# Decode attention over the cached values: pages regrouped by four sequences, the head pick and transpose reworked, and the third modulation moved to PSUM bank 7

A Trainium2 kernel in raw Bass, reviewed for correctness before it was run.

## The reference

~~~python
import jax, jax.numpy as jnp
from jax import lax
import numpy as np
D_MODEL = 1024
BATCH = 1
SEQ = 256
DEPTH = 1
DEC_BATCH = 8
DEC_SEQ = 1
PAST_LEN = 1024
PAGE_SIZE = 128
H_A = 8
DH_A = 64
Q_BLOCK = 128
FORGET_BIAS = 7.0
H_B = 4
DK_B = 64
DV_B = 128
GLA_RANK = 16
GLA_TAU = 16.0
GLA_CHUNK = 64
N_EXPERTS = 32
TOP_K = 4
D_FF = 1024
SWIGLU_LIMIT = 7.0
SWIGLU_ALPHA = 1.702
MOE_BLOCK = 128
RMS_EPS = 1e-6
W_A = H_A * DH_A
WK_B = H_B * DK_B
WV_B = H_B * DV_B
IN_SIZES = (W_A, W_A, W_A, H_A, WK_B, WK_B, WV_B, WV_B, GLA_RANK, D_MODEL, D_MODEL)
D_IN = sum(IN_SIZES)
kernel_name = "fox_gla_parallel_moe_adaln_step"
def rmsnorm(x, g):
    xf = x.astype(jnp.float32)
    y = xf * lax.rsqrt(jnp.mean(xf * xf, axis=-1, keepdims=True) + RMS_EPS)
    return (y * g.astype(jnp.float32)).astype(x.dtype)
def split_cols(z, sizes):
    idx = np.cumsum(np.array(sizes))[:-1].tolist()
    return jnp.split(z, idx, axis=-1)
def fox_attention(q, k, v, cq, ck, q_pos, k_pos):
    B, T, H, Dh = q.shape
    qbs = Q_BLOCK if T % Q_BLOCK == 0 else T
    nb = T // qbs
    scale = Dh ** -0.5
    q_blocks = q.reshape(B, nb, qbs, H, Dh).transpose(1, 0, 2, 3, 4)
    cq_blocks = cq.astype(jnp.float32).reshape(B, nb, qbs, H).transpose(1, 0, 3, 2)
    pos_blocks = q_pos.reshape(nb, qbs)
    ck_t = jnp.swapaxes(ck.astype(jnp.float32), 1, 2)
    def one_block(args):
        qi, cqi, pi = args
        s = jnp.einsum('bqhd,bshd->bhqs', qi, k).astype(jnp.float32) * scale
        s = s + cqi[..., :, None] - ck_t[..., None, :]
        causal = k_pos[None, :] <= pi[:, None]
        s = jnp.where(causal, s, -jnp.inf)
        p = jax.nn.softmax(s, axis=-1)
        return jnp.einsum('bhqs,bshd->bqhd', p.astype(v.dtype), v)
    o = lax.map(one_block, (q_blocks, cq_blocks, pos_blocks))
    return o.transpose(1, 0, 2, 3, 4).reshape(B, T, H, Dh)
def gla_recurrence(q, k, v, log_a, s0):
    B, T, H, K = q.shape
    V = v.shape[-1]
    C = GLA_CHUNK if T % GLA_CHUNK == 0 else T
    n = T // C
    def chunks(z):
        return z.reshape(B, n, C, H, z.shape[-1]).transpose(1, 0, 3, 2, 4).astype(jnp.float32)
    tril = jnp.tril(jnp.ones((C, C), dtype=bool))
    def step(S, inp):
        qc, kc, vc, ac = inp
        b = jnp.cumsum(ac, axis=2)
        diff = b[:, :, :, None, :] - b[:, :, None, :, :]
        decay = jnp.exp(jnp.where(tril[:, :, None], diff, -jnp.inf))
        A = jnp.einsum('bhtk,bhsk,bhtsk->bhts', qc, kc, decay)
        o = jnp.einsum('bhts,bhsv->bhtv', A, vc) + jnp.einsum('bhtk,bhkv->bhtv', qc * jnp.exp(b), S)
        b_last = b[:, :, -1, :]
        S_new = jnp.exp(b_last)[..., None] * S + jnp.einsum(
            'bhsk,bhsv->bhkv', kc * jnp.exp(b_last[:, :, None, :] - b), vc)
        return S_new, o
    S_fin, o = lax.scan(step, s0.astype(jnp.float32), (chunks(q), chunks(k), chunks(v), chunks(log_a)))
    o = o.transpose(1, 0, 3, 2, 4).reshape(B, T, H, V)
    return o, S_fin
def expert_ffn(xb, w_gu, b_gu, w_d, b_d):
    gu = xb @ w_gu + b_gu
    gate, up = jnp.split(gu, 2, axis=-1)
    gate = jnp.minimum(gate, SWIGLU_LIMIT)
    up = jnp.clip(up, -SWIGLU_LIMIT, SWIGLU_LIMIT)
    glu = gate * jax.nn.sigmoid(SWIGLU_ALPHA * gate)
    return ((up + 1) * glu) @ w_d + b_d
def moe(h, w_router, b_router, w_gu, b_gu, w_d, b_d):
    lead = h.shape[:-1]
    D = h.shape[-1]
    x = h.reshape(-1, D)
    N = x.shape[0]
    NK = N * TOP_K
    logits = (x @ w_router).astype(jnp.float32) + b_router.astype(jnp.float32)
    top_v, top_e = lax.top_k(logits, TOP_K)
    gates = jax.nn.softmax(top_v, axis=-1)
    flat_e = top_e.reshape(-1).astype(jnp.int32)
    order = jnp.argsort(flat_e)
    sorted_e = flat_e[order]
    counts = jnp.bincount(flat_e, length=N_EXPERTS).astype(jnp.int32)
    padded = (counts + MOE_BLOCK - 1) // MOE_BLOCK * MOE_BLOCK
    pad_end = jnp.cumsum(padded).astype(jnp.int32)
    pad_start = pad_end - padded
    grp_start = jnp.cumsum(counts).astype(jnp.int32) - counts
    rank = jnp.arange(NK, dtype=jnp.int32) - grp_start[sorted_e]
    dest_sorted = (pad_start[sorted_e] + rank).astype(jnp.int32)
    dest = jnp.zeros((NK,), jnp.int32).at[order].set(dest_sorted)
    n_blocks = -(-(NK + N_EXPERTS * (MOE_BLOCK - 1)) // MOE_BLOCK)
    R = n_blocks * MOE_BLOCK
    row_tok = jnp.zeros((R,), jnp.int32).at[dest].set(jnp.arange(NK, dtype=jnp.int32) // TOP_K)
    block_start = jnp.arange(n_blocks, dtype=jnp.int32) * MOE_BLOCK
    block_e = jnp.minimum(jnp.searchsorted(pad_end, block_start, side='right'), N_EXPERTS - 1)
    x_rows = x[row_tok].reshape(n_blocks, MOE_BLOCK, D)
    def run_block(args):
        xb, e = args
        return expert_ffn(xb, w_gu[e], b_gu[e], w_d[e], b_d[e])
    y_rows = lax.map(run_block, (x_rows, block_e)).reshape(R, D)
    y_sel = y_rows[dest].reshape(N, TOP_K, D)
    y = jnp.einsum('nk,nkd->nd', gates.astype(y_sel.dtype), y_sel)
    return y.reshape(*lead, D)
def decoder_layer(x, c, past, lw):
    (g_mix, g_ffn, w_ada, b_ada, w_in, b_f, w_alpha, b_alpha, g_gla,
     w_branch, w_o, w_router, b_router, w_gu, b_gu, w_d, b_d) = lw
    B, T, _ = x.shape
    mod = (jax.nn.silu(c) @ w_ada + b_ada)[:, None, :]
    sh1, sc1, gt1, sh2, sc2, gt2 = jnp.split(mod, 6, axis=-1)
    h = rmsnorm(x, g_mix) * (1 + sc1) + sh1
    qa, ka, va, fa, qb, kb, vb, rb, alr, ga, gb = split_cols(h @ w_in, IN_SIZES)
    qa = qa.reshape(B, T, H_A, DH_A)
    ka = ka.reshape(B, T, H_A, DH_A)
    va = va.reshape(B, T, H_A, DH_A)
    logf = jax.nn.log_sigmoid((fa + b_f).astype(jnp.float32))
    cum_new = jnp.cumsum(logf, axis=1)
    if past is None:
        pos = jnp.arange(T, dtype=jnp.int32)
        o_a = fox_attention(qa, ka, va, cum_new, cum_new, pos, pos)
        s0 = jnp.zeros((B, H_B, DK_B, DV_B), jnp.float32)
    else:
        k_past, v_past, logf_past, s0 = past
        P = k_past.shape[1]
        lp = logf_past.astype(jnp.float32)
        suffix = lax.cumsum(lp, axis=1, reverse=True) - lp
        ck = jnp.concatenate([-suffix, cum_new], axis=1)
        k_all = jnp.concatenate([k_past.astype(ka.dtype), ka], axis=1)
        v_all = jnp.concatenate([v_past.astype(va.dtype), va], axis=1)
        q_pos = P + jnp.arange(T, dtype=jnp.int32)
        k_pos = jnp.arange(P + T, dtype=jnp.int32)
        o_a = fox_attention(qa, k_all, v_all, cum_new, ck, q_pos, k_pos)
    log_a = jax.nn.log_sigmoid((alr @ w_alpha + b_alpha).astype(jnp.float32)) / GLA_TAU
    o_b, s_new = gla_recurrence((qb * DK_B ** -0.5).reshape(B, T, H_B, DK_B),
                                kb.reshape(B, T, H_B, DK_B),
                                vb.reshape(B, T, H_B, DV_B),
                                log_a.reshape(B, T, H_B, DK_B), s0)
    o_b = rmsnorm(o_b.astype(x.dtype), g_gla.reshape(H_B, DV_B))
    o_b = o_b.reshape(B, T, WV_B) * jax.nn.silu(rb)
    y_a = o_a.reshape(B, T, W_A) @ w_branch[:W_A]
    y_b = o_b @ w_branch[W_A:]
    mixed = (jax.nn.sigmoid(ga) * y_a + jax.nn.sigmoid(gb) * y_b) @ w_o
    x = x + gt1 * mixed
    h2 = rmsnorm(x, g_ffn) * (1 + sc2) + sh2
    x = x + gt2 * moe(h2, w_router, b_router, w_gu, b_gu, w_d, b_d)
    return x, ka, va, logf, s_new
def setup_inputs(seed: int = 0) -> dict:
    key = jax.random.key(seed)
    ks = jax.random.split(key, 40)
    n_pages = PAST_LEN // PAGE_SIZE
    n_phys = (DEC_BATCH * n_pages * 5) // 4
    f32 = jnp.float32
    def nrm(k, shape, scale):
        return jax.random.normal(k, shape, f32) * scale
    L = DEPTH
    d = D_MODEL
    inputs = {
        "x_prompt": nrm(ks[0], (BATCH, SEQ, d), 1.0),
        "x_sample": nrm(ks[1], (DEC_BATCH, DEC_SEQ, d), 1.0),
        "c_prompt": nrm(ks[2], (BATCH, d), 1.0),
        "c_sample": nrm(ks[3], (DEC_BATCH, d), 1.0),
        "cache_k": nrm(ks[4], (L, n_phys, PAGE_SIZE, H_A, DH_A), 1.0),
        "cache_v": nrm(ks[5], (L, n_phys, PAGE_SIZE, H_A, DH_A), 1.0),
        "cache_logf": jax.nn.log_sigmoid(FORGET_BIAS + nrm(ks[6], (L, n_phys, PAGE_SIZE, H_A), 1.0)),
        "state_gla": nrm(ks[7], (L, DEC_BATCH, H_B, DK_B, DV_B), 0.5),
        "page_table": jax.random.permutation(ks[8], n_phys)[:DEC_BATCH * n_pages]
                          .reshape(DEC_BATCH, n_pages).astype(jnp.int32),
        "g_mix": 1.0 + nrm(ks[9], (L, d), 0.01),
        "g_ffn": 1.0 + nrm(ks[10], (L, d), 0.01),
        "g_final": 1.0 + nrm(ks[11], (d,), 0.01),
        "w_ada": nrm(ks[12], (L, d, 6 * d), 0.5 * d ** -0.5),
        "b_ada": nrm(ks[13], (L, 6 * d), 0.01),
        "w_in": nrm(ks[14], (L, d, D_IN), d ** -0.5),
        "b_f": FORGET_BIAS + nrm(ks[15], (L, H_A), 0.5),
        "w_alpha": nrm(ks[16], (L, GLA_RANK, WK_B), GLA_RANK ** -0.5),
        "b_alpha": nrm(ks[17], (L, WK_B), 0.5),
        "g_gla": 1.0 + nrm(ks[18], (L, WV_B), 0.01),
        "w_branch": nrm(ks[19], (L, W_A + WV_B, d), W_A ** -0.5),
        "w_o": nrm(ks[20], (L, d, d), d ** -0.5),
        "w_router": nrm(ks[21], (L, d, N_EXPERTS), d ** -0.5),
        "b_router": nrm(ks[22], (L, N_EXPERTS), 0.01),
        "w_gu": nrm(ks[23], (L, N_EXPERTS, d, 2 * D_FF), d ** -0.5),
        "b_gu": nrm(ks[24], (L, N_EXPERTS, 2 * D_FF), 0.01),
        "w_d": nrm(ks[25], (L, N_EXPERTS, D_FF, d), D_FF ** -0.5),
        "b_d": nrm(ks[26], (L, N_EXPERTS, d), 0.01),
    }
    return inputs
def reference(x_prompt, x_sample, c_prompt, c_sample, cache_k, cache_v, cache_logf, state_gla,
              page_table, g_mix, g_ffn, g_final, w_ada, b_ada, w_in, b_f, w_alpha, b_alpha, g_gla,
              w_branch, w_o, w_router, b_router, w_gu, b_gu, w_d, b_d):
    n_pages = PAST_LEN // PAGE_SIZE
    db = x_sample.shape[0]
    xp = x_prompt
    xs = x_sample
    kp_l, vp_l, fp_l, sp_l = [], [], [], []
    ks_l, vs_l, fs_l, ss_l = [], [], [], []
    for layer in range(DEPTH):
        lw = (g_mix[layer], g_ffn[layer], w_ada[layer], b_ada[layer], w_in[layer], b_f[layer],
              w_alpha[layer], b_alpha[layer], g_gla[layer], w_branch[layer], w_o[layer],
              w_router[layer], b_router[layer], w_gu[layer], b_gu[layer], w_d[layer], b_d[layer])
        xp, kp, vp, fp, sp = decoder_layer(xp, c_prompt, None, lw)
        k_past = cache_k[layer][page_table].reshape(db, n_pages * PAGE_SIZE, H_A, DH_A)
        v_past = cache_v[layer][page_table].reshape(db, n_pages * PAGE_SIZE, H_A, DH_A)
        f_past = cache_logf[layer][page_table].reshape(db, n_pages * PAGE_SIZE, H_A)
        xs, ksm, vsm, fsm, ssm = decoder_layer(xs, c_sample, (k_past, v_past, f_past, state_gla[layer]), lw)
        kp_l.append(kp); vp_l.append(vp); fp_l.append(fp); sp_l.append(sp)
        ks_l.append(ksm); vs_l.append(vsm); fs_l.append(fsm); ss_l.append(ssm)
    y_prompt = rmsnorm(xp, g_final)
    y_sample = rmsnorm(xs, g_final)
    k_prompt = jnp.stack(kp_l, axis=0)
    v_prompt = jnp.stack(vp_l, axis=0)
    logf_prompt = jnp.stack(fp_l, axis=0)
    gla_prompt = jnp.stack(sp_l, axis=0)
    k_sample = jnp.stack(ks_l, axis=0)
    v_sample = jnp.stack(vs_l, axis=0)
    logf_sample = jnp.stack(fs_l, axis=0)
    gla_sample = jnp.stack(ss_l, axis=0)
    return (y_prompt, y_sample, k_prompt, v_prompt, logf_prompt, gla_prompt,
            k_sample, v_sample, logf_sample, gla_sample)
_drawn_inputs = setup_inputs
def setup_inputs(seed=0):
    import zlib
    import numpy as np
    out = dict(_drawn_inputs(seed))
    spreads = {}
    factors = {'cache_k': 6.706,
     'cache_v': 5.467,
     'cache_logf': 200.0,
     'g_mix': 3.969,
     'g_ffn': 13.88,
     'g_final': 187.055,
     'g_gla': 30.05,
     'b_router': 24.821,
     'b_gu': 100.561,
     'b_d': 200.0}
    for name, (base, spread) in spreads.items():
        noise = np.random.default_rng([zlib.crc32(name.encode()), seed]).standard_normal(out[name].shape)
        drawn = base * np.exp(spread * noise) if base else spread * noise
        out[name] = __import__('jax').numpy.asarray(drawn.astype(out[name].dtype))
    for name, factor in factors.items():
        out[name] = (out[name] * factor).astype(out[name].dtype)
    return out
~~~

## The kernel before

This version passed the check below.

Parts that the change does not touch are left out, as marked.

~~~python
from contextlib import ExitStack
import concourse.bass as bass
import numpy as np
from concourse import mybir
F32 = mybir.dt.float32
I32 = mybir.dt.int32
U32 = mybir.dt.uint32
ALU = mybir.AluOpType
ACT = mybir.ActivationFunctionType
AX_X = mybir.AxisListType.X
P = 128
D = 1024
KT = D // P
TP = 256
NS = 8
T = TP + NS
HA, DH = 8, 64
WA = HA * DH
HB, DK, DV = 4, 64, 128
CH = 64
NCH = TP // CH
PAGES, PAGE, N_PHYS = 8, 128, 80
NE, TOPK, FF = 32, 4, 1024
CAP = 64
PCAP = CAP - NS
QUADS = NE // 4
PAIRS = NE // 2
MAX_ROUNDS = -(-TP // PCAP)
EPS = 1e-6
LIMIT, ALPHA = 7.0, 1.702
SCALE = DH ** -0.5
TAU = 16.0
NEG = -1e30
EXP_CLAMP = 80.0
QA, KA, VA, FA = 0, 512, 1024, 1536
QB, KB, VB = 1544, 1800, 2056
RB, ALR, GA, GB = 2568, 3080, 3096, 4120
TOK_TILES = [(0, 128), (128, 128), (256, 8)]
ITEMS = (["ada0", "ada1", "ada2", "ada3", "qa", "ka", "va", "fqk", "K0", "K1", "vb", "K2", "K3", "rb"]
# ... lines 40 to 42 left out
WIN = {"qa": (QA, 512), "ka": (KA, 512), "va": (VA, 512), "fqk": (FA, 520), "vb": (VB, 512),
       "rb": (RB, 528), "ga0": (GA, 512), "ga1": (GA + 512, 512), "gb0": (GB, 512), "gb1": (GB + 512, 512)}
SLOTS = 6
SLOT = 528 * KT
EXPERT_SLOTS = [(len(ITEMS) + s) % SLOTS for s in range(SLOTS)]
VEC_ROWS = {"b_ada": (0, 48), "g_mix": (48, 8), "g_ffn": (56, 8), "g_final": (64, 8), "g_gla": (72, 4),
            "b_alpha": (76, 2)}
N_VEC = 78
N_SMALL = 800
def decoder_step(nc, x_prompt, x_sample, c_prompt, c_sample, cache_k, cache_v, cache_logf, state_gla,
# ... lines 53 to 56 left out
    with ExitStack() as ctx:
        def sb(name, shape, dt=F32):
            return ctx.enter_context(nc.sbuf_tensor(name, shape, dt))
        def sem(name):
            return ctx.enter_context(nc.semaphore(name))
        ps = ctx.enter_context(nc.psum_tensor("ps", [P, 8, 512], F32))
# ... lines 63 to 92 left out
        def part(base, rows, off, *dims):
# ... lines 94 to 97 left out
            if len(dims) == 3:
                return ap.rearrange("p (a b c) -> p a b c", b=dims[1], c=dims[2])
            return ap
        ALLP = slice(0, P)
        qT = part(zone, ALLP, 0, 4, T)
# ... lines 103 to 109 left out
        gbT = part(zone, ALLP, 8448, KT, T)
        past_lf = part(zone, ALLP, 1056, HA * NS, PAGES)
        past_suffix = part(zone, ALLP, 1568, HA * NS, PAGES)
        mod_rows = part(zone, ALLP, 4224, 512)
        vec_rows = part(zone, slice(0, N_VEC), 0, P)
        k_new_rows, v_new_rows = k_tok[0:NS, 2, :], k_tok[32:32 + NS, 2, :]
# ... lines 116 to 123 left out
        e_b = part(zone, ALLP, 8912, 2 * NCH, CH)
        q_rows = part(zone, slice(0, NS), 9936, WA)
        qe = part(zone, ALLP, 9424, 2, 2 * NCH, CH)
        masked = tok[:, 0, :].rearrange("p (n c) -> p n c", n=2)
        kd_tok = tok[0:CH, 0, :].rearrange("p (i c k) -> p i c k", i=2, c=NCH)
        vb_tok = tok[0:CH, 1:3, :].rearrange("p a (c v) -> p (a c) v", v=HB * DV)
        c_rows = hT[0:9, :, :].rearrange("p a b -> p (a b)")[:, 0:D]
        junk = hT[:, :, :].rearrange("p a b -> p (a b)")[:, D + 64:2 * D + 64]
        rstd_diag = attn[:, 0, :].rearrange("p (t c) -> p t c", t=3)
        al_nabs = part(zone, ALLP, 8400, 2, T)
        ob_sq = part(zone, ALLP, 1056, 4, T)
        ob_rs = part(zone, ALLP, 0, 4, T)
        obT = k_tok[:, :, :].rearrange("p a b -> p (a b)")[:, 0:4 * T].rearrange("p (h t) -> p h t", h=4)
        attn_flat = attn[:, :, :].rearrange("p a b -> p (a b)")
        A_T = attn_flat[0:CH, 0:1024].rearrange("p (i f c t) -> p i f (c t)", i=2, f=2, c=NCH)
        vb_rows = attn_flat[0:NS, 1024:1536]
        o_rows = vb_rows
        lf_rows = gla_S[0:NS * PAGES, :, :, :].rearrange("p a b c -> p (a b c)")
        acc = part(zone, ALLP, 0, KT, T)
        xg = part(zone, ALLP, 2112, KT, 4, CAP)
        gate_v = part(zone, ALLP, 4160, FF)
        hid = part(zone, ALLP, 5184, FF)
        b_gu_rows = part(zone, ALLP, 6208, 2 * FF)
        pick = part(zone, ALLP, 8256, 2, 4, PCAP)
        put = part(zone, ALLP, 8704, 3, 4, CAP)
        putT = part(zone, ALLP, 9472, 2, T)
        place = part(zone, ALLP, 10000, 3, NE)
        gates = part(zone, ALLP, 10096, 3, NE)
        w_r = part(zone, ALLP, 10192, KT, NE)
        k_flat = k_tok[:, :, :].rearrange("p a b -> p (a b)")
        b_d_sb = k_flat[0:NE, 0:D]
        gatesT = k_flat[0:NE, D:D + T]
# ... lines 156 to 159 left out
        ye_tok = [v_tok[:, :, :].rearrange("p a b -> p (a b)"), gla_S[:, :, :, :].rearrange("p a b c -> p (a b c)")]
        expert_row = dec_scores[:, :, :].rearrange("p a b -> p (a b)")[:, 0:4 * CAP].rearrange("p (e c) -> p e c", c=CAP)
        at = [0]
        def tiny(rows, *dims):
            off = at[0]
            at[0] += int(np.prod(dims))
            assert at[0] <= N_SMALL, at[0]
            return part(small, slice(0, rows), off, *dims)
        ssq = tiny(P, 3)
        rstd = tiny(P, 3)
        row_max = tiny(P, 16)
        row_sum = tiny(P, 16)
        row_inv = tiny(P, 16)
        b_last = tiny(P, 2 * NCH)
        la_new = tiny(P, 2, NS)
        qb_new = tiny(P, 2, NS, 2)
        qk_new = tiny(P, HA, NS)
        s_new = tiny(P, HA, NS)
        f_diag = tiny(NS, HA, NS)
        f_new = tiny(P, HA, NS)
        dec_max = tiny(P, HA * NS)
        dec_top = tiny(P, HA * NS)
        dec_diag = tiny(HA * NS, HA * NS)
        dec_inv = tiny(P, HA, NS)
        o_new = tiny(P, 4, NS)
        dec_m = tiny(HA * NS, 1)
        head_of_row = tiny(P, HA)
        to_row = tiny(P, NS, NS)
        logits = part(attn_flat, ALLP, 1024, 3, NE)
        rest = part(attn_flat, ALLP, 1120, 3, NE)
        chosen = part(attn_flat, ALLP, 1216, 3, NE)
        top8 = part(attn_flat, ALLP, 1312, 3, 8)
        keys8 = part(attn_flat, ALLP, 1336, 3, 8)
        b_r = part(attn_flat, ALLP, 1360, NE)
        rounds_f = tiny(P, 2)
        rounds_i = sb("rounds_i", [1, 1], I32)
        row_t = attn_flat[:, 384:384 + T]
        landed = [sem(f"landed{s}") for s in range(SLOTS)]
        items_used = sem("items_used")
        keys_used = sem("keys_used")
        vector_full, vector_free = sem("vector_full"), sem("vector_free")
        scalar_full, scalar_free = sem("scalar_full"), sem("scalar_free")
        query_full, query_free = sem("query_full"), sem("query_free")
        vstep, astep, gstep = sem("vstep"), sem("astep"), sem("gstep")
        named = {}
        def sig(name):
            if name not in named:
                named[name] = sem("s_" + name)
            return named[name]
        v_index, a_index, q_index = {}, {}, {}
        freed = {}
        slot_count = [0] * SLOTS
        landing = {}
        for n, item in enumerate(ITEMS):
            s = n % SLOTS
            slot_count[s] += 16 * (PAGES if item[0] == "K" else PAGES // 2 if item[0] == "V" else 1)
            landing[item] = (s, slot_count[s])
        def slot_ap(item):
            return ring[:, landing[item][0], :]
        def arrived(eng, item):
            eng.wait_ge(landed[landing[item][0]], landing[item][1])
        def gate_up_done(n, first):
            return n * 12 + (8 if first else 4)
        def down_done(n, last):
            return n * 12 + (12 if last else 20)
        def expert_load(kind, i, n, edge):
            at_ = (i if edge else i - 4) if kind == "gu" else (8 + i if edge else 16 + i)
            slot = EXPERT_SLOTS[at_ % SLOTS]
            return n * 12 + at_, slot, (n * 2 + (at_ // SLOTS + 1)) * 16 + slot_count[slot]
        def load_pages(eng, item, half, done):
            b, slot = int(item[1:]), landing[item][0]
            rows = (cache_k if item[0] == "K" else cache_v)[0].rearrange("n s h d -> n s (h d)")
            order = range(half * PAGES // 2, (half + 1) * PAGES // 2)
            pages = [eng.value_load(pages_row[0:1, b * PAGES + j:b * PAGES + j + 1], min_val=0, max_val=N_PHYS - 1)
                     for j in order]
            for j, page in zip(order, pages):
                eng.dma_start(ring[:, slot, j * WA:(j + 1) * WA],
                              rows[bass.ds(page, 1), :, :].rearrange("a s c -> (a s) c")).then_inc(done, 16)
        block = ctx.enter_context(nc.Block())
        @block.tensor
        def _(pe):
            def vector_bank():
                n = len(v_index)
                if n >= 3:
                    pe.wait_ge(vector_free, n - 2)
                return ps[:, 2 + n % 3, :]
            def vector_filled(ins, name):
                ins.then_inc(vector_full, 1)
                v_index[name] = len(v_index) + 1
            def scalar_bank():
                n = len(a_index)
                if n >= 2:
                    pe.wait_ge(scalar_free, n - 1)
                return ps[:, n % 2, :]
            def scalar_filled(ins, name):
                ins.then_inc(scalar_full, 1)
# ... lines 256 to 260 left out
            used = [0]
            def release(ins, item):
                ins.then_inc(items_used, 1)
                used[0] += 1
                freed[item] = (items_used, used[0])
            def transpose(out, in_):
                n = in_.shape[0]
                return pe.transpose(out, in_, ident[0:n, 0:n])
            pe.wait_ge(sig("ones"), 1)
            pe.wait_ge(sig("ident"), 1)
# ... lines 271 to 281 left out
                for t, (t0, tn) in enumerate(TOK_TILES):
                    ins = transpose(bank[:, t0:t0 + tn], tok[0:tn, t, k * P:(k + 1) * P])
                vector_filled(ins, f"xT{k}")
            def modulate(first, bank, n_parts):
                for n in n_parts:
                    item = f"ada{first + n}"
                    arrived(pe, item)
                    w = slot_ap(item)[:, 0:4096].rearrange("p (k c) -> p k c", k=2)
                    for kk in range(2):
                        for q in range(4):
                            ins = pe.matmul(bank[32 * q:32 * q + 32, :], cT[:, 2 * n + kk, :],
                                            w[:, kk, q * 512:(q + 1) * 512], start=(n == 0 and kk == 0),
                                            stop=(n == 3 and kk == 1), skip_group_check=True)
                    if n < 3:
                        release(ins, item)
                    elif first == 4:
                        ins.then_inc(sig("mod1_full"), 1)
                        freed[item] = (sig("mod1_full"), 1)
                    else:
                        vector_filled(ins, f"mod{first // 4}")
                        freed[item] = (vector_full, len(v_index))
            def turn_modulation(n):
                if n == 1:
                    pe.wait_ge(sig("mod1_rows"), 1)
                else:
                    from_vector(f"mod{n}")
                bank = vector_bank()
                for j in range(4):
                    ins = transpose(bank[:, j * P:(j + 1) * P], mod_rows[:, j * P:(j + 1) * P])
                vector_filled(ins, f"modT{n}")
            from_vector("cT")
            pe.wait_ge(sig("rstd_diag"), 1)
            bank = vector_bank()
            for t, (t0, tn) in enumerate(TOK_TILES):
                ins = pe.matmul(bank[:, t0:t0 + tn], ones[0:tn, :], rstd_diag[0:tn, t, 0:tn],
                                start=True, stop=True)
            vector_filled(ins, "rstd")
            modulate(0, vector_bank(), range(4))
            turn_modulation(0)
            def project(item, col, width, name, last=False, free=True):
                w = slot_ap(item)[:, 0:WIN[item][1] * KT].rearrange("p (k c) -> p k c", k=KT)
                c0 = col - WIN[item][0]
                to_vector = name == "fa"
                bank = vector_bank() if to_vector else scalar_bank()
                for k in range(KT):
                    if name == "q0":
# ... lines 328 to 330 left out
                if to_vector:
                    vector_filled(ins, name)
                else:
                    scalar_filled(ins, name)
                if last:
                    freed[item] = (scalar_full, len(a_index))
            def query_rows(b):
                if b >= 2:
# ... lines 339 to 341 left out
                ins.then_inc(query_full, 1)
            arrived(pe, "qa")
            for i in range(4):
                project("qa", QA + i * P, P, f"q{i}", last=(i == 3))
            arrived(pe, "ka")
            project("ka", KA, P, "k0")
            bank = vector_bank()
# ... lines 349 to 369 left out
            project("fqk", QB, P, "qb0")
            pe.wait_ge(sig("neg_cum"), 1)
            bank = vector_bank()
            for t, (t0, tn) in enumerate(TOK_TILES):
# ... lines 374 to 502 left out
            def gate_tile():
                item, m = gate_tiles.pop(0)
                if m == 0:
                    arrived(pe, item)
                project(item, WIN[item][0] + m * P, P, f"{item}_{m}", last=(m == 3))
            gate_tile()
            turn_modulation(1)
            gate_tile()
            from_vector("vb_rows")
            for b in range(NS):
                if b in (3, 6):
                    gate_tile()
                bank = vector_bank()
                vector_filled(pe.matmul(bank[:, :], ident[0:NS, b:b + 1].to_broadcast([NS, P]), vb_rows,
                                        start=True, stop=True), f"v_row{b}")
            gate_tile()
            from_vector("v_row7")
            state = slot_ap("state")[:, 0:NS * 2 * DV].rearrange("p (b i v) -> p b i v", b=NS, i=2)
            bank = vector_bank()
            out = bank[:, 0:64].rearrange("p (i f b) -> p i f b", i=2, f=2, b=16)[:, :, :, 0:NS]
# ... lines 523 to 526 left out
            vector_filled(ins, "ob_new")
            freed["state"] = (vector_full, len(v_index))
            gate_tile()
            pe.wait_ge(sig("ob_sq"), 1)
            for h in range(HB):
                bank = vector_bank()
                vector_filled(pe.matmul(bank[:, 0:T], ones[:, :], ob_sq[:, h, :], start=True, stop=True),
                              f"ob_ss{h}")
            pe.wait_ge(sig("dec_max"), 1)
            bank = vector_bank()
            vector_filled(transpose(bank[0:64, 0:P], dec_max), "dec_maxT")
            gate_tile()
            pe.wait_ge(sig("dec_diag"), 1)
            bank = vector_bank()
            vector_filled(pe.matmul(bank[:, 0:64], ones[0:64, :], dec_diag, start=True, stop=True), "dec_top")
            gate_tile()
            pe.wait_ge(sig("dec_probs"), 1)
            bank = vector_bank()
            vector_filled(pe.matmul(bank[:, :], ones[:, :], dec_scores[:, :, :].rearrange("p a b -> p (a b)"),
                                    start=True, stop=True), "dec_sums")
            pe.wait_ge(sig("values_cleared"), 1)
            def cached_values(b):
                arrived(pe, f"V{b}")
                pe.wait_ge(sig(f"second_half_V{b}"), 16 * (PAGES // 2))
                if b >= 2:
                    pe.wait_ge(sig("masked"), b - 1)
                v = slot_ap(f"V{b}")[:, 0:PAGES * WA].rearrange("p (j c) -> p j c", j=PAGES)
                for j in range(PAGES):
                    row = 32 * (j % 4)
                    ins = pe.matmul(ps[row:row + HA, 5 + b % 2, :], dec_scores[:, b:HA * NS:NS, j], v[:, j, :],
                                    start=(j < 4), stop=(j >= 4), skip_group_check=True)
                release(ins, f"V{b}")
            def sum_values(b):
                pe.wait_ge(sig("masked"), b + 1)
                pe.matmul(ps[0:NS, 7, :], to_row[:, b, :], masked[:, b % 2, :], start=(b == 0),
                          stop=(b == NS - 1)).then_inc(sig("values_summed"), 1)
            for b in range(NS):
                cached_values(b)
                if b:
                    sum_values(b - 1)
                for _ in range({0: 1, 1: 3, 2: 4}.get(b, 0)):
                    gate_tile()
            sum_values(NS - 1)
            modulate(8, vector_bank(), range(4))
            pe.wait_ge(sig("o_rows"), 1)
            bank = vector_bank()
            for i in range(4):
                ins = transpose(bank[:, i * NS:(i + 1) * NS], o_rows[:, i * P:(i + 1) * P])
            vector_filled(ins, "o_past")
            arrived(pe, "wb0")
            arrived(pe, "wb1")
            pe.wait_ge(sig("oT"), 1)
            wb = [slot_ap(f"wb{n}")[:, 0:4096].rearrange("p (k c) -> p k c", k=4) for n in range(2)]
            for m in range(KT):
                for n, src in enumerate((oT[:, :, :], obT)):
                    bank = vector_bank()
                    for k in range(4):
                        ins = pe.matmul(bank[:, 0:T], wb[n][:, k, m * P:(m + 1) * P], src[:, k, :],
                                        start=(k == 0), stop=(k == 3))
                    vector_filled(ins, f"y{n}_{m}")
                if m == 0:
                    turn_modulation(2)
            freed["wb0"] = freed["wb1"] = (vector_full, len(v_index))
            pe.wait_ge(sig("mixed"), 1)
            arrived(pe, "wo0")
            arrived(pe, "wo1")
            wo = [slot_ap(f"wo{n}")[:, 0:4096].rearrange("p (k c) -> p k c", k=4) for n in range(2)]
            for m in range(KT):
                bank = vector_bank()
# ... lines 596 to 598 left out
                vector_filled(ins, f"out{m}")
            freed["wo0"] = freed["wo1"] = (vector_full, len(v_index))
            def sum_squares(name, ready):
                bank = vector_bank()
# ... lines 603 to 661 left out
            def expert_slot(kind, i, n, edge):
                _, slot, value = expert_load(kind, i, n, edge)
                pe.wait_ge(landed[slot], value)
                return ring[:, slot, :]
            def gate_up(q, par, edge, cold):
# ... lines 667 to 676 left out
                for s in range(4):
# ... lines 678 to 681 left out
                    for kk in range(2):
                        k = 2 * s + kk
                        for c in range(4):
                            for j in range(2):
# ... lines 686 to 688 left out
                                if kk == 1 and c == 3:
                                    ins.then_inc(sig("slots_used"), 1)
            def turn_hidden(q, par, cold, first):
                pe.wait_ge(sig("hid_ready"), q * 2 + (par + 1))
                for g in range(2):
# ... lines 694 to 725 left out
            def combine(q, last):
                pe.wait_ge(sig("ye_ready"), q * 2 + 2)
                pe.wait_ge(sig("read"), q * 10 + 10)
                for m in range(KT):
# ... lines 730 to 736 left out
                    ins.then_inc(sig("summed"), 1)
            def quad(q, first, last, cold):
                gate_up(q, 0, first, cold)
                if not first:
# ... lines 741 to 782 left out
        def _(act):
            def dma(out, in_, name):
                act.dma_start(out, in_).then_inc(sig(name), 16)
            def row(vec, n):
                return vec[0].rearrange("(r p) -> r p", p=P)[0:n, :]
            dma(c_rows[0:1, :], c_prompt, "c_rows")
# ... lines 789 to 925 left out
            def take_output(q, par, last):
# ... lines 927 to 929 left out
                ins.then_inc(sig("ye_ready"), 1)
            def quad(q, first, last):
                sigmoid(q, 0)
                if not first:
# ... lines 934 to 952 left out
            act.wait_ge(sig("rounds"), 1)
            rounds = act.value_load(rounds_i[0:1, 0:1], min_val=1, max_val=MAX_ROUNDS)
            with act.If(rounds > 1):
                with act.Fori(1, rounds) as rnd:
# ... lines 957 to 962 left out
        def _(dve):
# ... lines 964 to 968 left out
            def take(name):
                dve.wait_ge(vector_full, v_index[name])
                return ps[:, 2 + (v_index[name] - 1) % 3, :]
            def give(ins, name, then_read=False):
                ins.then_inc(vector_free, 1)
                if then_read:
                    dve.wait_ge(vector_free, v_index[name])
            V = nc.vector
            vec = {name: vecT[:, r0:r0 + n] for name, (r0, n) in VEC_ROWS.items()}
            def across(ap, n):
                return ap.unsqueeze(2).to_broadcast([ap.shape[0], ap.shape[1], n])
            V.memset(ssq, 1.0).then_inc(sig("ssq_ones"), 1)
            V.memset(qk_new, 0.0)
            V.memset(qb_new, 0.0)
            V.memset(vecT[:, :], 0.0)
            V.memset(cT[:, :, :], 0.0)
            V.memset(to_row, 0.0)
            chain(V.memset(neg_cum[:, :], 0.0))
            V.memset(to_row.rearrange("p a b -> p (a b)")[:, 0:NS * NS:NS + 1], 1.0)
            give(V.tensor_copy(vecT[:, :], take("vectors")[:, 0:N_VEC]), "vectors")
            give(V.tensor_copy(cT[:, :, 0:9], take("cT")[:, 0:9 * KT].rearrange("p (k c) -> p k c", c=9)), "cT")
            for k in range(KT):
                give(V.tensor_copy(xT[:, k, :], take(f"xT{k}")[:, 0:T]), f"xT{k}")
            dve.wait_ge(sig("ssq"), 3)
            V.tensor_scalar(rstd, ssq, 1.0 / D, EPS, ALU.mult, ALU.add).then_inc(sig("x_var"), 1)
            dve.wait_ge(sig("x_rms"), 1)
            chain(V.reciprocal(rstd, rstd))
            dve.wait_ge(sig("ident"), 1)
            V.tensor_reduce(head_of_row, ident[:, :].rearrange("p (q h) -> p h q", h=32)[:, 0:HA, :], AX_X, ALU.add)
            for t in range(3):
                ins = V.tensor_scalar(rstd_diag[:, t, :], ident[:, :], rstd[:, t:t + 1], None, ALU.mult)
            ins.then_inc(sig("rstd_diag"), 1)
            def modulation_rows(n):
                give(V.tensor_copy(mod_rows, take(f"mod{n}")), f"mod{n}")
            def modulation(n):
                bank = take(f"modT{n}")
                b = vec["b_ada"][:, 16 * n:16 * n + 16].rearrange("p (q j) -> p q j", j=4)
                give(V.tensor_tensor(modT[:, 16 * n:16 * n + 16, :].rearrange("p (q j) c -> p q j c", j=4),
                                     bank.rearrange("p (j q c) -> p q j c", j=4, q=4)[:, :, :, 0:9],
                                     b.unsqueeze(3).to_broadcast([P, 4, 4, 9]), ALU.add),
                     f"modT{n}", then_read=True)
            def normed(gain, shift, g, scale, done):
                V.scalar_tensor_tensor(out=gain[:, :, :], in0=modT[:, scale:scale + KT, :], scalar=1.0,
# ... lines 1012 to 1016 left out
                for k in range(KT + 1):
# ... lines 1018 to 1021 left out
                    if k:
                        dve.wait_ge(sig(done + "_scaled"), k)
                        V.tensor_scalar(hT[:, k - 1, 0:TP], hT[:, k - 1, 0:TP], modT[:, shift + k - 1, 0:1], None,
                                        ALU.add).then_inc(sig(done), 1)
            give(V.tensor_copy(row_t, take("rstd")[:, 0:T]), "rstd", then_read=True)
            modulation_rows(0)
            modulation(0)
            normed(gain1, 0, "g_mix", KT, "hT")
# ... lines 1030 to 1071 left out
            V.tensor_tensor(f_diag, across(ident[0:HA, 0:HA], NS),
                            fT[:, TP:T].unsqueeze(1).to_broadcast([HA, HA, NS]), ALU.mult)\
                .then_inc(sig("neg_cum"), 1)
            bank = take("f_tok")
            V.tensor_copy(f_tok[:, 0:2, :], bank[:, 0:2 * HA].rearrange("p (t h) -> p t h", h=HA))
# ... lines 1077 to 1184 left out
            for h in range(HB):
                give(V.tensor_copy(obT[:, h, 0:TP], take(f"ob{h}")[:, 0:TP]), f"ob{h}")
            dve.wait_ge(sig("mod1_full"), 1)
            V.tensor_copy(mod_rows, ps[:, 7, :]).then_inc(sig("mod1_rows"), 1)
            give(V.tensor_copy(past_suffix, take("page_sums")[:, :].rearrange("p (a j) -> p a j", j=PAGES)),
                 "page_sums", then_read=True)
# ... lines 1191 to 1222 left out
            give(V.tensor_copy(obT[:, :, TP:T], bank[:, 0:64].rearrange("p (h b) -> p h b", h=4)[:, :, 0:NS]),
                 "ob_new", then_read=True)
            V.tensor_tensor(ob_sq, obT, obT, ALU.mult).then_inc(sig("ob_sq"), 1)
            for h in range(HB):
                give(V.tensor_scalar(ob_rs[:, h, :], take(f"ob_ss{h}")[:, 0:T], 1.0 / DV, EPS, ALU.mult, ALU.add),
                     f"ob_ss{h}", then_read=(h == HB - 1))
            bank = take("dec_maxT")
            give(V.tensor_reduce(dec_m, bank[0:64, 0:P], AX_X, ALU.max), "dec_maxT", then_read=True)
            V.tensor_scalar(dec_diag, ident[0:64, 0:64], dec_m, None, ALU.mult).then_inc(sig("dec_diag"), 1)
            give(V.tensor_copy(dec_top, take("dec_top")[:, 0:64]), "dec_top", then_read=True)
            V.tensor_tensor(ds_, ds_, dec_top.unsqueeze(2).to_broadcast([P, HA * NS, PAGES]), ALU.subtract)
            V.tensor_tensor(s_new, s_new, dec_top.rearrange("p (h b) -> p h b", b=NS), ALU.subtract)\
                .then_inc(sig("dec_shift"), 1)
# ... lines 1236 to 1240 left out
                                             in1=rbT[:, h, :], op0=ALU.mult, op1=ALU.mult)
            ins.then_inc(sig("gla_done"), 1)
            bank = take("dec_sums")
            dve.wait_ge(sig("dec_probs"), 1)
            inv = dec_inv.rearrange("p h b -> p (h b)")
            give(V.tensor_reduce(inv, bank[:, :].rearrange("p (a j) -> p a j", j=PAGES), AX_X, ALU.add), "dec_sums",
                 then_read=True)
            chain(V.tensor_tensor(inv, inv, s_new.rearrange("p h b -> p (h b)"), ALU.add))
            chain(V.reciprocal(inv, inv))
            p_new = s_new.rearrange("p (i f) b -> p i f b", f=2)
            inv4 = dec_inv.rearrange("p (i f) b -> p i f b", f=2)
            for f in range(2):
                half = slice(64 * f, 64 * f + 64)
                ins = V.tensor_tensor(o_new[half, :, :], vT[half, :, TP:T], p_new[half, :, f, :], ALU.mult)
            chain(ins)
            for b in range(NS):
                dve.wait_ge(*freed[f"V{b}"])
                V.tensor_tensor(masked[:, b % 2, :].rearrange("p (h d) -> p h d", h=HA),
                                ps[:, 5 + b % 2, :].rearrange("p (h d) -> p h d", h=HA),
                                across(head_of_row, DH), ALU.mult).then_inc(sig("masked"), 1)
            dve.wait_ge(sig("values_summed"), NS)
            V.tensor_copy(o_rows, ps[0:NS, 7, :]).then_inc(sig("o_rows"), 1)
            modulation_rows(2)
            o_past = take("o_past")[:, 0:4 * NS].rearrange("p (i b) -> p i b", b=NS)
            give(V.tensor_tensor(o_new, o_new, o_past, ALU.add), "o_past", then_read=True)
            for f in range(2):
                half = slice(64 * f, 64 * f + 64)
                ins = V.tensor_tensor(oT[half, :, TP:T], o_new[half, :, :], inv4[half, :, f, :], ALU.mult)
            ins.then_inc(sig("oT"), 1)
            dve.wait_ge(scalar_free, a_index["gb1_3"])
            for m in range(KT):
                give(V.tensor_tensor(hT[:, m, :], take(f"y0_{m}")[:, 0:T], gaT[:, m, :], ALU.mult), f"y0_{m}")
                give(V.tensor_tensor(gbT[:, m, :], take(f"y1_{m}")[:, 0:T], gbT[:, m, :], ALU.mult), f"y1_{m}",
                     then_read=True)
                ins = V.tensor_tensor(hT[:, m, :], hT[:, m, :], gbT[:, m, :], ALU.add)
                if m == 0:
                    modulation(2)
            ins.then_inc(sig("mixed"), 1)
            for m in range(KT):
                branch, gate, tmp = take(f"out{m}")[:, 0:T], 16 + m, o_new[:, m % 4, :]
                V.tensor_tensor(tmp, branch[:, TP:T], modT[:, gate, 1:9], ALU.mult)
                give(V.scalar_tensor_tensor(out=xT[:, m, 0:TP], in0=branch[:, 0:TP], scalar=modT[:, gate, 0:1],
                                            in1=xT[:, m, 0:TP], op0=ALU.mult, op1=ALU.add), f"out{m}",
                     then_read=True)
                V.tensor_tensor(xT[:, m, TP:T], xT[:, m, TP:T], tmp, ALU.add).then_inc(sig("x1"), 1)
            def rms_row(name, rms_ready):
                give(V.tensor_scalar(row_t, take(name)[:, 0:T], 1.0 / D, EPS, ALU.mult, ALU.add), name,
                     then_read=True)
                dve.wait_ge(sig(rms_ready), 1)
                chain(V.reciprocal(row_t, row_t))
# ... lines 1291 to 1298 left out
            for t, (t0, tn) in enumerate(TOK_TILES):
                ins = V.tensor_tensor(logits[0:tn, t, :], bank[0:tn, t * NE:(t + 1) * NE], b_r[0:tn, :], ALU.add)
            give(ins, "logits", then_read=True)
            for t in range(3):
                ins = V.max(out=top8[:, t, :], in_=logits[:, t, :])
# ... lines 1304 to 1330 left out
            def set_put(q, qq):
# ... lines 1332 to 1336 left out
                V.tensor_tensor(put[0:NS, 2, :, PCAP:CAP], ident[0:NS, 0:NS].unsqueeze(1).to_broadcast([NS, 4, NS]),
                                gates[0:NS, 2, bass.ds(qq * 4, 4)].unsqueeze(2).to_broadcast([NS, 4, NS]), ALU.mult)\
                    .then_inc(sig("put_ready"), 1)
            def swiglu(q, par, first):
                n = q * 2 + par
                dve.wait_ge(sig("slots_used"), gate_up_done(n, first))
                V.tensor_scalar(gate_v, ps[:, 0:2, :].rearrange("p a b -> p (a b)"),
                                LIMIT, None, ALU.min).then_inc(sig("gate_ready"), 1)
# ... lines 1345 to 1352 left out
            def add_quad(q):
                for m in range(KT):
                    dve.wait_ge(sig("summed"), q * KT + (KT + m + 1))
                    V.tensor_tensor(acc[:, m, :], acc[:, m, :], ps[:, 6 + m % 2, 0:T], ALU.add)\
                        .then_inc(sig("added"), 1)
            def quad(q, qq, first, last, cold):
                swiglu(q, 0, first)
                set_put(q, qq)
# ... lines 1361 to 1423 left out
        def _(sp):
# ... lines 1425 to 1427 left out
            def load(item):
                n = ITEMS.index(item)
                if n >= SLOTS:
                    before_ = ITEMS[n - SLOTS]
                    sp.wait_ge(*freed[before_])
                    if before_ == "state":
                        sp.wait_ge(sig("state_stored"), 16)
# ... lines 1435 to 1448 left out
                elif item[0] in "KV":
                    b = int(item[1:])
                    if not loaded_pages[0]:
                        sp.wait_ge(sig("pages"), 32)
                        loaded_pages[0] = True
                    for half in range(2 if item[0] == "K" else 1):
# ... lines 1455 to 1485 left out
            def load_expert(kind, n, pair, edge, phase_one=False):
                for i in range(8 if kind == "gu" else 4):
                    number, slot, _ = expert_load(kind, i, n, edge)
                    if phase_one and number < SLOTS:
                        sp.wait_ge(*freed[ITEMS[len(ITEMS) - SLOTS + number]])
                    else:
                        sp.wait_ge(sig("slots_used"), number + (1 - SLOTS))
# ... lines 1493 to 1497 left out
                    sp.dma_start(ring[:, slot, 0:4096].rearrange("p (k c) -> p k c", k=k),
                                 src.rearrange("e p k c -> (e p) k c")).then_inc(landed[slot], 16)
            def load_round(rnd):
                n, phase_one = rnd * PAIRS, isinstance(rnd, int)
# ... lines 1502 to 1525 left out
        def _(pool):
# ... lines 1527 to 1543 left out
            nc.gpsimd.iota(slots_iota[:, :], pattern=[[1, PCAP]], base=0, channel_multiplier=0,
                           allow_small_or_imprecise_dtypes=True).then_inc(sig("tri"), 1)
            pool.wait_ge(sig("pages"), 32)
            nc.gpsimd.indirect_dma_start(
                out=lf_rows, out_offset=None, in_=cache_logf[0].rearrange("n s h -> n (s h)"),
# ... lines 1549 to 1553 left out
            def load_values(item):
                pool.wait_ge(*freed[ITEMS[ITEMS.index(item) - SLOTS]])
                load_pages(pool, item, 1, sig(f"second_half_{item}"))
            for b in (0, 1):
# ... lines 1558 to 1574 left out
_INS = ["x_prompt", "x_sample", "c_prompt", "c_sample", "cache_k", "cache_v", "cache_logf", "state_gla",
        "page_table", "g_mix", "g_ffn", "g_final", "w_ada", "b_ada", "w_in", "b_f", "w_alpha", "b_alpha",
        "g_gla", "w_branch", "w_o", "w_router", "b_router", "w_gu", "b_gu", "w_d", "b_d"]
_OUTS = [(1, TP, D), (NS, 1, D), (1, 1, TP, HA, DH), (1, 1, TP, HA, DH), (1, 1, TP, HA), (1, 1, HB, DK, DV),
         (1, NS, 1, HA, DH), (1, NS, 1, HA, DH), (1, NS, 1, HA), (1, NS, HB, DK, DV)]
def kernel(**inputs):
# ... lines 1581 to 1584 left out
    for name in _INS:
        a = np.ascontiguousarray(inputs[name])
        arrays[f"in_{name}"] = a
        args.append(nc.dram_tensor(f"in_{name}", a.shape, mybir.dt.from_np(a.dtype), kind="ExternalInput").ap())
    for i, shape in enumerate(_OUTS):
        args.append(nc.dram_tensor(f"out_{i}", shape, F32, kind="ExternalOutput").ap())
# ... lines 1591 to 1594 left out
~~~

## The change

Each value item now carries two pages of four sequences instead of eight pages of one, so the four row quadrants of a PSUM bank hold four sequences and accumulate over four items. One masking product, one set of four transposes and one reduce then serve a whole group, which replaces eight maskings and the `to_row` matmuls. The third modulation accumulates in bank 7, like the second, so that it can overlap the end of the attention. The constants, memsets and semaphores of the old row sum are dropped.

~~~diff
--- before.py
+++ after.py
@@ -136,9 +136,8 @@
         obT = k_tok[:, :, :].rearrange("p a b -> p (a b)")[:, 0:4 * T].rearrange("p (h t) -> p h t", h=4)
         attn_flat = attn[:, :, :].rearrange("p a b -> p (a b)")
         A_T = attn_flat[0:CH, 0:1024].rearrange("p (i f c t) -> p i f (c t)", i=2, f=2, c=NCH)
         vb_rows = attn_flat[0:NS, 1024:1536]
-        o_rows = vb_rows
         lf_rows = gla_S[0:NS * PAGES, :, :, :].rearrange("p a b c -> p (a b c)")
         acc = part(zone, ALLP, 0, KT, T)
         xg = part(zone, ALLP, 2112, KT, 4, CAP)
         gate_v = part(zone, ALLP, 4160, FF)
@@ -183,9 +182,9 @@
         dec_inv = tiny(P, HA, NS)
         o_new = tiny(P, 4, NS)
         dec_m = tiny(HA * NS, 1)
         head_of_row = tiny(P, HA)
-        to_row = tiny(P, NS, NS)
+        o_past = tiny(P, 4, NS)
         logits = part(attn_flat, ALLP, 1024, 3, NE)
         rest = part(attn_flat, ALLP, 1120, 3, NE)
         chosen = part(attn_flat, ALLP, 1216, 3, NE)
         top8 = part(attn_flat, ALLP, 1312, 3, 8)
@@ -225,14 +224,17 @@
         def expert_load(kind, i, n, edge):
             at_ = (i if edge else i - 4) if kind == "gu" else (8 + i if edge else 16 + i)
             slot = EXPERT_SLOTS[at_ % SLOTS]
             return n * 12 + at_, slot, (n * 2 + (at_ // SLOTS + 1)) * 16 + slot_count[slot]
+        def page_of(item, n):
+            i = int(item[1:])
+            return (i, n) if item[0] == "K" else (4 * (i // 4) + n % 4, 2 * (i % 4) + n // 4)
         def load_pages(eng, item, half, done):
-            b, slot = int(item[1:]), landing[item][0]
+            slot = landing[item][0]
             rows = (cache_k if item[0] == "K" else cache_v)[0].rearrange("n s h d -> n s (h d)")
             order = range(half * PAGES // 2, (half + 1) * PAGES // 2)
-            pages = [eng.value_load(pages_row[0:1, b * PAGES + j:b * PAGES + j + 1], min_val=0, max_val=N_PHYS - 1)
-                     for j in order]
+            at_ = [b * PAGES + j for b, j in (page_of(item, n) for n in order)]
+            pages = [eng.value_load(pages_row[0:1, a:a + 1], min_val=0, max_val=N_PHYS - 1) for a in at_]
             for j, page in zip(order, pages):
                 eng.dma_start(ring[:, slot, j * WA:(j + 1) * WA],
                               rows[bass.ds(page, 1), :, :].rearrange("a s c -> (a s) c")).then_inc(done, 16)
         block = ctx.enter_context(nc.Block())
@@ -293,17 +295,17 @@
                                             w[:, kk, q * 512:(q + 1) * 512], start=(n == 0 and kk == 0),
                                             stop=(n == 3 and kk == 1), skip_group_check=True)
                     if n < 3:
                         release(ins, item)
-                    elif first == 4:
-                        ins.then_inc(sig("mod1_full"), 1)
-                        freed[item] = (sig("mod1_full"), 1)
+                    elif first:
+                        ins.then_inc(sig(f"mod{first // 4}_full"), 1)
+                        freed[item] = (sig(f"mod{first // 4}_full"), 1)
                     else:
                         vector_filled(ins, f"mod{first // 4}")
                         freed[item] = (vector_full, len(v_index))
             def turn_modulation(n):
-                if n == 1:
-                    pe.wait_ge(sig("mod1_rows"), 1)
+                if n:
+                    pe.wait_ge(sig(f"mod{n}_rows"), 1)
                 else:
                     from_vector(f"mod{n}")
                 bank = vector_bank()
                 for j in range(4):
@@ -544,36 +546,36 @@
             bank = vector_bank()
             vector_filled(pe.matmul(bank[:, :], ones[:, :], dec_scores[:, :, :].rearrange("p a b -> p (a b)"),
                                     start=True, stop=True), "dec_sums")
             pe.wait_ge(sig("values_cleared"), 1)
-            def cached_values(b):
-                arrived(pe, f"V{b}")
-                pe.wait_ge(sig(f"second_half_V{b}"), 16 * (PAGES // 2))
-                if b >= 2:
-                    pe.wait_ge(sig("masked"), b - 1)
-                v = slot_ap(f"V{b}")[:, 0:PAGES * WA].rearrange("p (j c) -> p j c", j=PAGES)
-                for j in range(PAGES):
-                    row = 32 * (j % 4)
-                    ins = pe.matmul(ps[row:row + HA, 5 + b % 2, :], dec_scores[:, b:HA * NS:NS, j], v[:, j, :],
-                                    start=(j < 4), stop=(j >= 4), skip_group_check=True)
-                release(ins, f"V{b}")
-            def sum_values(b):
-                pe.wait_ge(sig("masked"), b + 1)
-                pe.matmul(ps[0:NS, 7, :], to_row[:, b, :], masked[:, b % 2, :], start=(b == 0),
-                          stop=(b == NS - 1)).then_inc(sig("values_summed"), 1)
-            for b in range(NS):
-                cached_values(b)
-                if b:
-                    sum_values(b - 1)
-                for _ in range({0: 1, 1: 3, 2: 4}.get(b, 0)):
+            def cached_values(i):
+                item, group = f"V{i}", i // 4
+                arrived(pe, item)
+                pe.wait_ge(sig(f"second_half_{item}"), 16 * (PAGES // 2))
+                v = slot_ap(item)[:, 0:PAGES * WA].rearrange("p (j c) -> p j c", j=PAGES)
+                for n in range(PAGES):
+                    b, j = page_of(item, n)
+                    row = 32 * (b % 4)
+                    ins = pe.matmul(ps[row:row + HA, 5 + group, :], dec_scores[:, b:HA * NS:NS, j], v[:, n, :],
+                                    start=(j == 0), stop=(j == PAGES - 1), skip_group_check=True)
+                release(ins, item)
+            def turn_values(group):
+                pe.wait_ge(sig("masked"), group + 1)
+                bank = vector_bank()
+                for i in range(4):
+                    ins = transpose(bank[:, i * P:(i + 1) * P], masked[:, group, i * P:(i + 1) * P])
+                vector_filled(ins, f"o_past{group}")
+            for i in range(NS):
+                cached_values(i)
+                if i == 5:
+                    turn_values(0)
+                for _ in range({0: 1, 1: 3, 2: 4}.get(i, 0)):
                     gate_tile()
-            sum_values(NS - 1)
-            modulate(8, vector_bank(), range(4))
-            pe.wait_ge(sig("o_rows"), 1)
-            bank = vector_bank()
-            for i in range(4):
-                ins = transpose(bank[:, i * NS:(i + 1) * NS], o_rows[:, i * P:(i + 1) * P])
-            vector_filled(ins, "o_past")
+            mod2_bank = ps[:, 7, :]
+            pe.wait_ge(sig("mod1_rows"), 1)
+            modulate(8, mod2_bank, [0])
+            turn_values(1)
+            modulate(8, mod2_bank, [1, 2, 3])
             arrived(pe, "wb0")
             arrived(pe, "wb1")
             pe.wait_ge(sig("oT"), 1)
             wb = [slot_ap(f"wb{n}")[:, 0:4096].rearrange("p (k c) -> p k c", k=4) for n in range(2)]
@@ -981,11 +983,9 @@
             V.memset(qk_new, 0.0)
             V.memset(qb_new, 0.0)
             V.memset(vecT[:, :], 0.0)
             V.memset(cT[:, :, :], 0.0)
-            V.memset(to_row, 0.0)
-            chain(V.memset(neg_cum[:, :], 0.0))
-            V.memset(to_row.rearrange("p a b -> p (a b)")[:, 0:NS * NS:NS + 1], 1.0)
+            V.memset(neg_cum[:, :], 0.0)
             give(V.tensor_copy(vecT[:, :], take("vectors")[:, 0:N_VEC]), "vectors")
             give(V.tensor_copy(cT[:, :, 0:9], take("cT")[:, 0:9 * KT].rearrange("p (k c) -> p k c", c=9)), "cT")
             for k in range(KT):
                 give(V.tensor_copy(xT[:, k, :], take(f"xT{k}")[:, 0:T]), f"xT{k}")
@@ -1252,22 +1252,29 @@
             for f in range(2):
                 half = slice(64 * f, 64 * f + 64)
                 ins = V.tensor_tensor(o_new[half, :, :], vT[half, :, TP:T], p_new[half, :, f, :], ALU.mult)
             chain(ins)
-            for b in range(NS):
-                dve.wait_ge(*freed[f"V{b}"])
-                V.tensor_tensor(masked[:, b % 2, :].rearrange("p (h d) -> p h d", h=HA),
-                                ps[:, 5 + b % 2, :].rearrange("p (h d) -> p h d", h=HA),
+            def mask_values(group):
+                dve.wait_ge(*freed[f"V{4 * group + 3}"])
+                V.tensor_tensor(masked[:, group, :].rearrange("p (h d) -> p h d", h=HA),
+                                ps[:, 5 + group, :].rearrange("p (h d) -> p h d", h=HA),
                                 across(head_of_row, DH), ALU.mult).then_inc(sig("masked"), 1)
-            dve.wait_ge(sig("values_summed"), NS)
-            V.tensor_copy(o_rows, ps[0:NS, 7, :]).then_inc(sig("o_rows"), 1)
-            modulation_rows(2)
-            o_past = take("o_past")[:, 0:4 * NS].rearrange("p (i b) -> p i b", b=NS)
-            give(V.tensor_tensor(o_new, o_new, o_past, ALU.add), "o_past", then_read=True)
+            def add_values(group):
+                bank = take(f"o_past{group}")
+                give(V.tensor_reduce(o_past[:, :, 4 * group:4 * group + 4],
+                                     bank.rearrange("p (i b x) -> p i b x", i=4, b=4)[:, :, :, 0:HA], AX_X, ALU.add),
+                     f"o_past{group}", then_read=True)
+            mask_values(0)
+            add_values(0)
+            mask_values(1)
+            add_values(1)
+            chain(V.tensor_tensor(o_new, o_new, o_past, ALU.add))
             for f in range(2):
                 half = slice(64 * f, 64 * f + 64)
                 ins = V.tensor_tensor(oT[half, :, TP:T], o_new[half, :, :], inv4[half, :, f, :], ALU.mult)
             ins.then_inc(sig("oT"), 1)
+            dve.wait_ge(sig("mod2_full"), 1)
+            V.tensor_copy(mod_rows, ps[:, 7, :]).then_inc(sig("mod2_rows"), 1)
             dve.wait_ge(scalar_free, a_index["gb1_3"])
             for m in range(KT):
                 give(V.tensor_tensor(hT[:, m, :], take(f"y0_{m}")[:, 0:T], gaT[:, m, :], ALU.mult), f"y0_{m}")
                 give(V.tensor_tensor(gbT[:, m, :], take(f"y1_{m}")[:, 0:T], gbT[:, m, :], ALU.mult), f"y1_{m}",
~~~

## The check

The check is the build for the chip, then a run in the instruction-level simulator with its race detector on. The run must end, and the outputs must be finite and agree with the reference within bounds. The ways it can end:

A. it passes
B. a data race: two accesses to the same memory (SBUF, PSUM or DRAM) that nothing orders, a PSUM bank conflict among them
C. a semaphore race: a wait that different increments can meet, or an increment or clear that is not ordered with a wait and can change what the wait sees
D. deadlock or hang: instructions wait on each other for ever, whether the build finds the cycle, the simulator stops, or the run times out
E. NaN or inf turns up in an output or on the way
F. wrong values: finite, but they differ from the reference by more than the check allows
G. a read of memory that was never written or still holds another tile's data, or an access out of bounds
H. the build refuses the kernel: no space, an operand or instruction that the hardware rules do not allow, or a check of the builder such as low-precision accumulation
I. the chip stops the program with an error

## The review, before the run

**Page mapping.** For V items `page_of` gives b = 4·(i//4) + n%4 and j = 2·(i%4) + n//4. Items V0 to V3 cover sequences 0–3 with pages 0–7 once each, and V4 to V7 cover sequences 4–7. Loader and consumer call the same function. K items keep (i, n). The page counts per half are unchanged, so `landed` and `second_half_V*` still add up.

**Accumulation.** Sequence b writes quadrant b%4 of bank 5+group, with `start=(j == 0)` and `stop=(j == PAGES - 1)`. The PSUM page of the Trainium skill says zero regions are per bank and quadrant, so the four open groups do not clear one another. The other rows of each quadrant rely on `values_cleared`, as before.

**Mask and turn.** DVE waits on `freed["V3"]` or `freed["V7"]`, in-order PE releases, before reading bank 5 or 6. PE writes bank 6 while DVE reads bank 5. `masked[:, group, :]` is written once per group, and PE waits `masked >= group + 1`. After the transpose, bank column i·128 + 32·b + x holds row 32·b + x. Reducing x over 0:8 keeps the one matching head and gives `o_past[:, i, 4*group + b]`, the layout of `o_new`. `then_read` on `o_past1` covers both reduces, and the new `chain` covers the read of `o_new` for `oT`.

**Banks and progress.** `vector_bank` order is dec_sums, o_past0, o_past1, y0_0, y1_0, modT2, and DVE gives them back in that order. PE needs `masked` 1 only after V5 and `masked` 2 only after V7 and ada8, so no cycle appears.

**Bank 7 and `mod_rows`.** PE waits `mod1_rows` before overwriting the bank. DVE waits `mod2_full` before copying, and PE waits `mod2_rows` before transposing. The later copy meets no other visible user of that zone range. `freed["ada11"]` becomes (`mod2_full`, 1), which is sound.

**Space.** `o_past` takes 32 columns where `to_row` took 64.

**Startup memsets: least trust.** The old code had `chain(V.memset(neg_cum[:, :], 0.0))`. That made DVE wait for its own completion after the memsets of `vecT`, `cT` and `to_row`. It ordered the two `to_row` memsets, but also these pairs:
- `V.memset(vecT[:, :], 0.0)` before `V.tensor_copy(vecT[:, :], take("vectors")...)`;
- `V.memset(cT[:, :, :], 0.0)` before `V.tensor_copy(cT[:, :, 0:9], ...)`.

The new line is a bare memset. The only wait left before the `vecT` copy is `vector_full >= 1` inside `take`. PE raises it after waiting for `ones`, `ident` and, as far as the visible code shows, the loaded rows. None of these follows the `vecT` memset. `ssq_ones` is raised by an earlier instruction, so it cannot cover it either. Nothing then orders two overlapping DVE writes through a semaphore.

The VectorE page says the per-instruction DRAIN does not make a same-engine read-after-write safe. It does not measure write-after-write, and in-order writes may well give the right bytes. A detector that wants a completion wait would still report the pair. The rest of the visible DVE code never leaves overlapping writes without a `chain`, a `then_read`, another wait of DVE on its own increment or a round trip through another engine, and the old `to_row` pair was itself separated this way. The later `neg_cum`, `qk_new` and `qb_new` writes are safe, since `then_read` on `rstd` comes first.

**Numerics.** The same products are summed in another order, so the bounds are not at risk.

The remaining doubt is whether the detector exempts write-after-write on one engine.

A 0.35, B 0.55, C 0.02, D 0.02, E 0.01, F 0.02, G 0.01, H 0.02, I 0.00

Forecast: B

## The result

The version failed with a data race.

~~~text
RaceCondition: Single-core race (core 0)
WRITE(vecT) without proper synchronization with prior op WRITE(vecT) which is DVE instruction #4, but this WRITE is only synchronized with DVE instructions through #0.
Prior Instruction I-4601 : DVE Memset out=[dt.float32@vecT_set:[[78, 128], [1, 78]]] mode=Const constant=0 
Current Instruction I-4605 : DVE TensorCopy wait:S[vector_full]>=1 out=[dt.float32@vecT_set:[[78, 128], [1, 78]]] in=[dt.float32@ps_set+1024:[[4096, 128], [1, 78]]]  update:S[vector_free]++1
~~~

## The repair

A later version passed the same check. Against the failing version:

~~~diff
--- before.py
+++ after.py
@@ -978,19 +978,19 @@
             V = nc.vector
             vec = {name: vecT[:, r0:r0 + n] for name, (r0, n) in VEC_ROWS.items()}
             def across(ap, n):
                 return ap.unsqueeze(2).to_broadcast([ap.shape[0], ap.shape[1], n])
             V.memset(ssq, 1.0).then_inc(sig("ssq_ones"), 1)
             V.memset(qk_new, 0.0)
             V.memset(qb_new, 0.0)
             V.memset(vecT[:, :], 0.0)
             V.memset(cT[:, :, :], 0.0)
-            V.memset(neg_cum[:, :], 0.0)
+            chain(V.memset(neg_cum[:, :], 0.0))
             give(V.tensor_copy(vecT[:, :], take("vectors")[:, 0:N_VEC]), "vectors")
             give(V.tensor_copy(cT[:, :, 0:9], take("cT")[:, 0:9 * KT].rearrange("p (k c) -> p k c", c=9)), "cT")
             for k in range(KT):
                 give(V.tensor_copy(xT[:, k, :], take(f"xT{k}")[:, 0:T]), f"xT{k}")
             dve.wait_ge(sig("ssq"), 3)
             V.tensor_scalar(rstd, ssq, 1.0 / D, EPS, ALU.mult, ALU.add).then_inc(sig("x_var"), 1)
             dve.wait_ge(sig("x_rms"), 1)
             chain(V.reciprocal(rstd, rstd))
             dve.wait_ge(sig("ident"), 1)
~~~

## Why

The fault lies in the startup memsets of the DVE block, away from the regrouped attention code. The passing version had these lines:

- `V.memset(to_row, 0.0)`
- `chain(V.memset(neg_cum[:, :], 0.0))`
- `V.memset(to_row.rearrange("p a b -> p (a b)")[:, 0:NS * NS:NS + 1], 1.0)`

The `chain` stood between two writes of `to_row`, the zero fill and the diagonal of ones, so it ordered that pair. When the change dropped `to_row`, it also dropped the `chain` and left `V.memset(neg_cum[:, :], 0.0)`.

That `chain` also ordered pairs that remain. From its use, it makes DVE wait until the wrapped instruction has completed. The earlier memsets on the same in-order queue are then taken as complete too. One of them is `V.memset(vecT[:, :], 0.0)`.

The next instruction to write those bytes is `give(V.tensor_copy(vecT[:, :], take("vectors")[:, 0:N_VEC]), "vectors")`. Without the `chain`, its only wait is the one inside `take`, printed by the tool as `wait:S[vector_full]>=1`. PE raises that semaphore when the bank is filled.

The tool's numbers fit the code. Counting the memsets in order gives `ssq` as 1, `qk_new` as 2, `qb_new` as 3 and `vecT` as 4, so `vecT` is the "DVE instruction #4" of the message. "Only synchronized with DVE instructions through #0" says that the wait on `vector_full` brings knowledge of no DVE instruction at all. It does not even cover the `ssq` memset, which raises `ssq_ones`. Both accesses cover 128 partitions by 78 columns of `vecT`, so they overlap fully. The detector asks for a completion wait between these two overlapping DVE writes, and program order is not enough for it.

The repair puts back one line, `chain(V.memset(neg_cum[:, :], 0.0))`. DVE then waits for the completion of the last memset before it issues the `vecT` copy. This is a real ordering by semaphore, placed ahead of the later writer, so it cures the missing order and does not hide it. The same wait covers `V.memset(cT[:, :, :], 0.0)` against the copy into `cT[:, :, 0:9]`.

The repair diff holds nothing else, and the later version passed. `page_of`, the quadrant accumulation, `mask_values`, `add_values`, `turn_values` and the move of the third modulation to bank 7 therefore have no part in this failure. They pass the check once the wait is back.

The evidence leaves two things open. The tool stopped at the first pair, so whether it would have reported the `cT` pair too was not run. Wrapping the `vecT` memset alone might also have satisfied the check on `vecT`, but that was not run, and it would not by itself wait for the later `cT` memset.

## On a chip

Harm on a chip is not shown. The VectorE page of the Trainium skill says the DRAIN does not make a same-engine read-after-write safe, but it reports no measurement of two overlapping writes, and here the copy also waits for PE to fill a bank. If the zero fill did land after the copy, `vecT` would hold zeros in place of biases and gains; nothing above shows that it would.

## The review in hindsight

The review was right in both letter and place. The deciding step was to ask what the removed `chain` had ordered besides the `to_row` pair. It listed the `vecT` memset against the `vecT` copy, and that is the pair the tool printed. It then asked what the one remaining wait, `vector_full >= 1`, could prove, and found that nothing on its path followed the memset. It also saw that `ssq_ones` comes from an earlier instruction and cannot help. The message's "through #0" confirms this more strongly than the review claimed.

The 0.35 left on a pass came from doubt over whether the detector exempts overlapping writes on one engine. The review had evidence against an exemption in hand: the old code put a `chain` between its two `to_row` writes. It noted this and still kept the doubt, which was cautious but not an error. Its findings on the regrouped pages, the banks and the third modulation agree with the later pass.

## What to carry to other kernels

When a change deletes a buffer, check every wait deleted with it: a completion wait on an in-order engine also orders the earlier compute instructions there (not the DMA transfers that engine started), including pairs that have nothing to do with the buffer. For each pair of overlapping writes on DVE, such as a memset and the copy that fills the same tile, name the semaphore wait or the explicit drain between the two. A wait on another engine counts only if that engine's increment is itself ordered after the completion of the first write.
